# Preloading all eight x tiles, six of them into free ring space, and reordering the opening layer norm, modulation and transpose phase across the engines

A Trainium2 kernel in raw Bass, reviewed for correctness before it was run.

## The reference

~~~python
import jax, jax.numpy as jnp
from jax import lax
import numpy as np
D_MODEL = 1024
BATCH = 1
SEQ = 1024
DEPTH = 1
CHUNK = 64
HG_HEADS = 4
HG_DK = 128
HG_DV = 128
HG_QK_W = HG_HEADS * HG_DK
HG_V_W = HG_HEADS * HG_DV
ATT_HEADS = 8
ATT_KV_HEADS = 2
ATT_GROUP = ATT_HEADS // ATT_KV_HEADS
ATT_DH = 64
ATT_Q_W = ATT_HEADS * ATT_DH
ATT_KV_W = ATT_KV_HEADS * ATT_DH
WINDOW = 128
WINDOW_CHUNKS = WINDOW // CHUNK
MIX_W = HG_V_W + ATT_Q_W
IN_WIDTHS = (HG_QK_W, HG_QK_W, HG_V_W, HG_V_W, ATT_Q_W, ATT_KV_W, ATT_KV_W)
IN_DIM = sum(IN_WIDTHS)
IN_SPLITS = tuple(sum(IN_WIDTHS[:i + 1]) for i in range(len(IN_WIDTHS) - 1))
N_BUCKETS = 32
MAX_DISTANCE = 128
N_GROUPS = 4
EXPERTS_PER_GROUP = 8
N_EXPERTS = N_GROUPS * EXPERTS_PER_GROUP
TOP_K = 2
D_EXPERT = 512
EXPERT_BLOCK = 256
ALPHA = (2.0 * DEPTH) ** 0.25
BETA = (8.0 * DEPTH) ** -0.25
EPS = 1e-5
kernel_name = "hybrid_hgrn2_swa_sink_hmoe_block"
def _layer_norm(x, gain=None, bias=None):
    xf = x.astype(jnp.float32)
    mu = jnp.mean(xf, axis=-1, keepdims=True)
    var = jnp.mean(jnp.square(xf - mu), axis=-1, keepdims=True)
    y = (xf - mu) * lax.rsqrt(var + EPS)
    if gain is not None:
        y = y * gain.astype(jnp.float32) + bias.astype(jnp.float32)
    return y.astype(x.dtype)
def _t5_buckets():
    qpos = np.arange(CHUNK)[:, None]
    kpos = np.arange(WINDOW_CHUNKS * CHUNK)[None, :] - (WINDOW_CHUNKS - 1) * CHUNK
    n = qpos - kpos
    half = N_BUCKETS // 2
    ret = (n < 0).astype(np.int32) * half
    n = np.abs(n)
    max_exact = half // 2
    large = max_exact + (np.log(np.maximum(n, 1) / max_exact) / np.log(MAX_DISTANCE / max_exact)
                         * (half - max_exact)).astype(np.int32)
    large = np.minimum(large, half - 1)
    return (ret + np.where(n < max_exact, n, large)).astype(np.int32)
def _hgrn2(hq, hf, hi, hgate, lb, norm_g):
    B, S, _ = hq.shape
    n_c = S // CHUNK
    f = lb + (1.0 - lb) * jax.nn.sigmoid(hf.astype(jnp.float32))
    logf = jnp.log(f)
    k = 1.0 - f
    q = jax.nn.silu(hq.astype(jnp.float32))
    v = hi.astype(jnp.float32)
    def to_chunks(t, d):
        return t.reshape(B, n_c, CHUNK, HG_HEADS, d).transpose(1, 0, 3, 2, 4)
    xs = (to_chunks(q, HG_DK), to_chunks(k, HG_DK), to_chunks(v, HG_DV), to_chunks(logf, HG_DK))
    tril = jnp.tril(jnp.ones((CHUNK, CHUNK), dtype=bool))
    def step(state, inp):
        qc, kc, vc, lc = inp
        bcum = jnp.cumsum(lc, axis=2)
        diff = bcum[:, :, :, None, :] - bcum[:, :, None, :, :]
        decay = jnp.exp(jnp.where(tril[:, :, None], diff, -jnp.inf))
        scores = jnp.einsum('bhtd,bhsd,bhtsd->bhts', qc, kc, decay)
        o = (jnp.einsum('bhts,bhsv->bhtv', scores, vc)
             + jnp.einsum('bhtd,bhdv->bhtv', qc * jnp.exp(bcum), state))
        blast = bcum[:, :, -1:, :]
        state = (jnp.exp(blast[:, :, 0, :])[..., None] * state
                 + jnp.einsum('bhsd,bhsv->bhdv', kc * jnp.exp(blast - bcum), vc))
        return state, o
    s0 = jnp.zeros((B, HG_HEADS, HG_DK, HG_DV), jnp.float32)
    _, o = lax.scan(step, s0, xs)
    o = o.transpose(1, 0, 3, 2, 4).reshape(B, S, HG_HEADS, HG_DV)
    o = o * lax.rsqrt(jnp.mean(jnp.square(o), axis=-1, keepdims=True) + EPS) * norm_g.astype(jnp.float32)
    o = o.reshape(B, S, HG_V_W) * jax.nn.silu(hgate.astype(jnp.float32))
    return o.astype(hq.dtype)
def _swa_sink_attention(q, k, v, sinks, rel_bias):
    B, S = q.shape[0], q.shape[1]
    n_c = S // CHUNK
    band = WINDOW_CHUNKS * CHUNK
    qb = q.reshape(B, n_c, CHUNK, ATT_KV_HEADS, ATT_GROUP, ATT_DH)
    pad = ((0, 0), (WINDOW_CHUNKS - 1, 0), (0, 0), (0, 0), (0, 0))
    kc = jnp.pad(k.reshape(B, n_c, CHUNK, ATT_KV_HEADS, ATT_DH), pad)
    vc = jnp.pad(v.reshape(B, n_c, CHUNK, ATT_KV_HEADS, ATT_DH), pad)
    kb = jnp.concatenate([kc[:, j:j + n_c] for j in range(WINDOW_CHUNKS)], axis=2)
    vb = jnp.concatenate([vc[:, j:j + n_c] for j in range(WINDOW_CHUNKS)], axis=2)
    s = jnp.einsum('bcqhgd,bckhd->bhgcqk', qb, kb).astype(jnp.float32) * (ATT_DH ** -0.5)
    bias = rel_bias.astype(jnp.float32)[jnp.asarray(_t5_buckets())]
    bias = bias.transpose(2, 0, 1).reshape(ATT_KV_HEADS, ATT_GROUP, CHUNK, band)
    s = s + bias[None, :, :, None]
    valid = (jnp.arange(n_c)[:, None] + jnp.arange(band)[None, :] // CHUNK) >= (WINDOW_CHUNKS - 1)
    s = jnp.where(valid[:, None, :], s, -jnp.inf)
    sink = sinks.astype(jnp.float32).reshape(ATT_KV_HEADS, ATT_GROUP)[None, :, :, None, None, None]
    m = jnp.maximum(jnp.max(s, axis=-1, keepdims=True), sink)
    p = jnp.exp(s - m)
    p = p / (jnp.sum(p, axis=-1, keepdims=True) + jnp.exp(sink - m))
    o = jnp.einsum('bhgcqk,bckhd->bcqhgd', p.astype(v.dtype), vb)
    return o.reshape(B, S, ATT_Q_W)
def _mixer(h, w_in, b_in, w_out, lb, hg_norm, sinks, rel_bias):
    B, S, _ = h.shape
    z = h @ w_in + b_in
    hq, hf, hi, hg, aq, ak, av = jnp.split(z, IN_SPLITS, axis=-1)
    o_rec = _hgrn2(hq, hf, hi, hg, lb, hg_norm)
    o_att = _swa_sink_attention(aq.reshape(B, S, ATT_HEADS, ATT_DH),
                                ak.reshape(B, S, ATT_KV_HEADS, ATT_DH),
                                av.reshape(B, S, ATT_KV_HEADS, ATT_DH), sinks, rel_bias)
    return jnp.concatenate([o_rec, o_att], axis=-1) @ w_out
def _hier_moe(h, w_group, b_group, w_sub, b_sub, w1, w3, w2):
    B, S, D = h.shape
    T = B * S
    xt = h.reshape(T, D)
    g_logits = (xt @ w_group + b_group).astype(jnp.float32)
    p_group = jax.nn.softmax(g_logits, axis=-1)
    _, g_sel = lax.top_k(g_logits, 1)
    p_sel = jnp.take_along_axis(p_group, g_sel, axis=1)
    e_logits = (xt @ w_sub + b_sub).astype(jnp.float32).reshape(T, N_GROUPS, EXPERTS_PER_GROUP)
    e_logits = jnp.take_along_axis(e_logits, g_sel[:, :, None], axis=1)[:, 0]
    top_v, top_i = lax.top_k(e_logits, TOP_K)
    weights = p_sel * jax.nn.softmax(top_v, axis=-1)
    eid = (g_sel * EXPERTS_PER_GROUP + top_i).astype(jnp.int32)
    A = T * TOP_K
    e_flat = eid.reshape(A)
    t_flat = jnp.repeat(jnp.arange(T, dtype=jnp.int32), TOP_K)
    w_flat = weights.reshape(A)
    se, st, sw = lax.sort((e_flat, t_flat, w_flat), num_keys=1, is_stable=True)
    counts = jnp.zeros((N_EXPERTS,), jnp.int32).at[e_flat].add(1)
    pcounts = (counts + EXPERT_BLOCK - 1) // EXPERT_BLOCK * EXPERT_BLOCK
    pend = jnp.cumsum(pcounts)
    pstart = pend - pcounts
    start = jnp.cumsum(counts) - counts
    dest = pstart[se] + jnp.arange(A, dtype=jnp.int32) - start[se]
    P = A + N_EXPERTS * EXPERT_BLOCK
    n_blocks = P // EXPERT_BLOCK
    slot_tok = jnp.full((P,), T, jnp.int32).at[dest].set(st)
    slot_w = jnp.zeros((P,), jnp.float32).at[dest].set(sw)
    blk_e = jnp.minimum(jnp.searchsorted(pend, jnp.arange(n_blocks, dtype=jnp.int32) * EXPERT_BLOCK,
                                         side='right'), N_EXPERTS - 1).astype(jnp.int32)
    x_pad = jnp.concatenate([xt, jnp.zeros((1, D), xt.dtype)], axis=0)
    xb = x_pad[slot_tok].reshape(n_blocks, EXPERT_BLOCK, D)
    def expert_block(args):
        xblk, e = args
        hid = jax.nn.silu(xblk @ w1[e]) * (xblk @ w3[e])
        return hid @ w2[e]
    yb = lax.map(expert_block, (xb, blk_e)).reshape(P, D)
    out = jnp.zeros((T + 1, D), h.dtype).at[slot_tok].add(yb * slot_w[:, None].astype(h.dtype))[:T]
    return out.reshape(B, S, D)
def setup_inputs(seed: int = 0) -> dict:
    key = jax.random.key(seed)
    ks = jax.random.split(key, 24)
    L, D = DEPTH, D_MODEL
    def nrm(k, shape, scale):
        return jax.random.normal(k, shape, jnp.float32) * scale
    col_scale = jnp.concatenate([
        jnp.ones((2 * HG_QK_W,), jnp.float32), jnp.full((HG_V_W,), BETA, jnp.float32),
        jnp.ones((HG_V_W + ATT_Q_W + ATT_KV_W,), jnp.float32), jnp.full((ATT_KV_W,), BETA, jnp.float32)])
    return {
        "x": nrm(ks[0], (BATCH, SEQ, D), 1.0),
        "c": nrm(ks[1], (BATCH, D), 1.0),
        "w_in": nrm(ks[2], (L, D, IN_DIM), D ** -0.5) * col_scale,
        "b_in": nrm(ks[3], (L, IN_DIM), 0.02),
        "w_out": nrm(ks[4], (L, MIX_W, D), MIX_W ** -0.5) * BETA,
        "hg_lower": nrm(ks[5], (L + 1, HG_QK_W), 1.0),
        "hg_norm": 1.0 + nrm(ks[6], (L, HG_DV), 0.02),
        "attn_sinks": nrm(ks[7], (L, ATT_HEADS), 0.5),
        "rel_bias": nrm(ks[8], (N_BUCKETS, ATT_HEADS), 0.5),
        "ada_w": nrm(ks[9], (L, D, 6 * D), 0.5 * D ** -0.5),
        "ada_b": nrm(ks[10], (L, 6 * D), 0.02),
        "ln1_g": 1.0 + nrm(ks[11], (L, D), 0.02),
        "ln1_b": nrm(ks[12], (L, D), 0.02),
        "ln2_g": 1.0 + nrm(ks[13], (L, D), 0.02),
        "ln2_b": nrm(ks[14], (L, D), 0.02),
        "w_group": nrm(ks[15], (L, D, N_GROUPS), D ** -0.5),
        "b_group": nrm(ks[16], (L, N_GROUPS), 0.01),
        "w_sub": nrm(ks[17], (L, D, N_EXPERTS), D ** -0.5),
        "b_sub": nrm(ks[18], (L, N_EXPERTS), 0.01),
        "w1": nrm(ks[19], (L, N_EXPERTS, D, D_EXPERT), D ** -0.5),
        "w3": nrm(ks[20], (L, N_EXPERTS, D, D_EXPERT), D ** -0.5) * BETA,
        "w2": nrm(ks[21], (L, N_EXPERTS, D_EXPERT, D), D_EXPERT ** -0.5) * BETA,
    }
def reference(x, c, w_in, b_in, w_out, hg_lower, hg_norm, attn_sinks, rel_bias, ada_w, ada_b,
              ln1_g, ln1_b, ln2_g, ln2_b, w_group, b_group, w_sub, b_sub, w1, w3, w2):
    lower_bounds = jnp.cumsum(jax.nn.softmax(hg_lower.astype(jnp.float32), axis=0), axis=0)
    cond = jax.nn.silu(c)
    for l in range(DEPTH):
        mod = cond @ ada_w[l] + ada_b[l]
        sh1, sc1, gt1, sh2, sc2, gt2 = [m[:, None, :] for m in jnp.split(mod, 6, axis=-1)]
        h = _layer_norm(x) * (1.0 + sc1) + sh1
        mix = _mixer(h, w_in[l], b_in[l], w_out[l], lower_bounds[l], hg_norm[l], attn_sinks[l], rel_bias)
        x = _layer_norm(ALPHA * x + gt1 * mix, ln1_g[l], ln1_b[l])
        h = _layer_norm(x) * (1.0 + sc2) + sh2
        ffn = _hier_moe(h, w_group[l], b_group[l], w_sub[l], b_sub[l], w1[l], w3[l], w2[l])
        x = _layer_norm(ALPHA * x + gt2 * ffn, ln2_g[l], ln2_b[l])
    return x
_drawn_inputs = setup_inputs
def setup_inputs(seed=0):
    import zlib
    import numpy as np
    out = dict(_drawn_inputs(seed))
    spreads = {}
    factors = {'b_in': 8.0,
     'hg_lower': 8.0,
     'hg_norm': 38.069,
     'attn_sinks': 64.0,
     'rel_bias': 8.0,
     'ada_b': 7.154,
     'ln1_g': 7.925,
     'ln1_b': 8.016,
     'ln2_g': 7.618,
     'ln2_b': 7.876,
     'b_group': 64.0,
     'b_sub': 64.0,
     'w_group': 5.041,
     'w_sub': 5.306,
     'w1': 4.964,
     'w3': 4.593,
     'w2': 4.613}
    for name, (base, spread) in spreads.items():
        noise = np.random.default_rng([zlib.crc32(name.encode()), seed]).standard_normal(out[name].shape)
        drawn = base * np.exp(spread * noise) if base else spread * noise
        out[name] = __import__('jax').numpy.asarray(drawn.astype(out[name].dtype))
    for name, factor in factors.items():
        out[name] = (out[name] * factor).astype(out[name].dtype)
    return out
~~~

## The kernel before

This version passed the check below.

Parts that the change does not touch are left out, as marked.

~~~python
from contextlib import ExitStack
import numpy as np
import concourse.bass as bass
from concourse import mybir
P = 128
D = 1024
T = 1024
KD = D // P
NT = T // P
CHUNK = 64
HEADS = 4
HALF = 512
UNITS = HEADS * 2
LEVELS = [32, 16, 8, 4, 2, 1]
AH = 8
KVH = 2
GRP = 4
DH = 64
BAND = 192
DIFFS = 320
NG = 4
EPG = 8
DE = 512
BLK = 64
NE = 32
MAX_BLOCKS = 2 * T // BLK + NE
MAX_EXPERT = T // BLK
ALPHA = 2.0 ** 0.25
EPS = 1e-5
NEG = -1.0e30
SLOT = 4096
OUTS = [((1, 1024, 1024), "float32")]
def block_kernel(nc, x, c, w_in, b_in_row, b_in_cols, w_out, hg_lower_cols, hg_norm, attn_sinks, rel_bias,
# ... lines 34 to 36 left out
    ALU, ACT, AX = mybir.AluOpType, mybir.ActivationFunctionType, mybir.AxisListType
    ctx = ExitStack()
    with ctx:
        def sb(name, shape, dt=f32):
            return ctx.enter_context(nc.sbuf_tensor(name, shape, dt))
        def sem(name):
            return ctx.enter_context(nc.semaphore(name))
        ring = sb("ring", [P, 6 * SLOT])
        hx = sb("hx", [P, NT * D])
        area = sb("area", [P, 17792])
        cf = sb("cf", [P, 2 * P + MAX_BLOCKS + MAX_EXPERT + NT])
        masks = sb("masks", [P, 7 * P], u8)
        ones = sb("ones", [P, P])
        mean = sb("mean", [P, P])
# ... lines 51 to 55 left out
        def slot(s):
            return ring[:, s * SLOT:(s + 1) * SLOT]
        mixT = ring[:, 4 * SLOT:6 * SLOT].rearrange("p (m t) -> p m t", m=8)
        hT = hx[:, :].rearrange("p (k t) -> p k t", k=KD)
        x2 = hx[:, :].rearrange("p (t d) -> p t d", t=NT)
# ... lines 61 to 66 left out
            cut[0] += n
            assert cut[0] <= 17792, cut[0]
            return area[:, cut[0] - n:cut[0]]
        vtok = part(NT * 640).rearrange("p (t v) -> p t v", t=NT)
        kT = part(T)
        bias = part(AH * BAND).rearrange("p (h k) -> p h k", h=AH)
        sa_all = [part(64 + GRP * BAND) for _ in range(2)]
        ptp = part(GRP * CHUNK)
        pto = part(GRP * P)
        hg0 = cut[0]
        sg, fbuf, bcum, kbuf, score, qdec, kdec = (part(HALF) for _ in range(7))
        qbuf = [part(HALF) for _ in range(2)]
        ebuf = [part(HALF) for _ in range(2)]
        xbuf = [part(HALF) for _ in range(2)]
        state = part(8 * P).rearrange("p (c v) -> p c v", c=8)
        kdT, sq, rms = sa_all[0][:, 0:HALF], sa_all[1][:, 0:HALF], pto
        cut[0] = hg0
        xin = [part(D) for _ in range(2)]
        xn = [part(D) for _ in range(2)]
        acc = [part(HALF) for _ in range(2)]
        adarow = part(2048)
        trep = area[:, 0:AH * DIFFS].rearrange("p (h m) -> p h m", h=AH)
        wide_masks = area[:, 3072:3072 + 7 * P].bitcast(i32)
        relb = kT
        cond_wide = area[:, 4096:4096 + KD * P].rearrange("p (k m) -> p k m", k=KD)
        hirow = part(HALF)
        onehot = sa_all[1][:, 0:DIFFS]
        rowbuf = pto
        cut[0] = 0
        gt1 = part(D)
        g1, b1 = part(D), part(D)
        xr = [part(D) for _ in range(2)]
        rbuf = [part(D) for _ in range(2)]
        h2T = [part(D) for _ in range(2)]
        wr = part(KD * 36).rearrange("p (k n) -> p k n", k=KD)
# ... lines 102 to 116 left out
        g2, b2 = part(D), part(D)
        ya = [ring[:, t * D:(t + 1) * D] for t in range(NT)]
        yb = [ring[:, (NT + t) * D:(NT + t + 1) * D] for t in range(NT)]
        at = [0]
        def bit(*shape):
# ... lines 122 to 127 left out
            return v
        stats = bit(2, 12)
        mv = bit(2, 2)
        rstd = bit(2, 1)
        lowc = bit(2, HEADS)
        lowd = bit(HEADS)
# ... lines 134 to 136 left out
        norm, eps = bit(1), bit(1)
        rel_src = bit(AH)
        carry = bit(P)
        sink = bit(AH)
        mx = bit(2, GRP)
        sums, esink, rden = bit(2, GRP), bit(2, GRP), bit(2, GRP)
# ... lines 143 to 156 left out
        eix = sb("eix", [P, NT, 8], u32)
        sloti = sb("sloti", [P, 2, NT], i32)
        bitsi = sb("bitsi", [P, 2, NT], i32)
        yrowi = sb("yrowi", [P, 2, NT], i32)
        nblki = sb("nblki", [P, NE], i32)
        bendi = sb("bendi", [P, NE], i32)
        row0i = sb("row0i", [P, MAX_BLOCKS], i32)
        slot_tok = sb("slot_tok", [P, MAX_BLOCKS + 2], i32)
        pick = sb("pick", [P, 1], i32)
        ps = ctx.enter_context(nc.psum_tensor("ps", [P, 8 * 512], f32))
        def bank(b, n=1):
            return ps[:, b * 512:(b + n) * 512]
        diffs_d = nc.dram_tensor("diffs_d", [P, AH, DIFFS], f32).ap()
        gates_d = nc.dram_tensor("gates_d", [2, D], f32).ap()
        n2_d = nc.dram_tensor("n2_d", [T, D], f32).ap()
        y_d = nc.dram_tensor("y_d", [2 * T + BLK, D], f32).ap()
        piece_in = [sem(f"piece_in{s}") for s in range(5)]
        consts_in, cols_in, rows_in, x_in = sem("consts_in"), sem("cols_in"), sem("rows_in"), [sem("x_in0"), sem("x_in1")]
        set_up, filled = sem("set_up"), sem("filled")
        cond_in, cond_e, cond_ready = sem("cond_in"), sem("cond_e"), sem("cond_ready")
        xn_ready, xt_done, xt_evac = sem("xn_ready"), sem("xt_done"), sem("xt_evac")
        ada_summed, mod_done, mod_taken, mod_read, row_out = sem("ada_summed"), sem("mod_done"), sem("mod_taken"), sem("mod_read"), sem("row_out")
        lowexp = sem("lowexp")
        rel_rows, trep_done, trep_read, diffs_out, bias_in, bias_ready = (
            sem("rel_rows"), sem("trep_done"), sem("trep_read"), sem("diffs_out"), sem("bias_in"), sem("bias_ready"))
        v_done, v_evac = sem("v_done"), sem("v_evac")
        z_done, z_act, z_dve, z_sig, q_dec = (sem(n) for n in ("z_done", "z_act", "z_dve", "z_sig", "q_dec"))
        var_ready, rstd_ready, rms_ready = sem("var_ready"), sem("rstd_ready"), sem("rms_ready")
        o_scaled = sem("o_scaled")
        h_ready, xv_evac = sem("h_ready"), sem("xv_evac")
        row_ready, sa_clear = sem("row_ready"), sem("sa_clear")
        s_done, s_shift, p_exp, p_ready, pt_done, pt_evac, o_done, o_evac, sa_read = (sem(n) for n in (
            "s_done", "s_shift", "p_exp", "p_ready", "pt_done", "pt_evac", "o_done", "o_evac", "sa_read"))
        f_ready, lf_ready, scanned, e_in, e_out, x_ready, gram_done, gram_read = (sem(n) for n in (
            "f_ready", "lf_ready", "scanned", "e_in", "e_out", "x_ready", "gram_done", "gram_read"))
# ... lines 192 to 212 left out
        W_COL = {"hq": 0, "hf": 512, "hi": 1024, "hg": 1536, "aq": 2048, "kv": 2560}
        Z0 = 10
        Z_ALL = Z0 + 3 * UNITS
# ... lines 216 to 220 left out
            return slot(place[name][0])[:, 0:KD * n].rearrange("p (k f) -> p k f", k=KD)
        def halves(buf, w):
            v = buf.rearrange("p (n two w) -> p n two w", two=2, w=w)
            return v[:, :, 0, :], v[:, :, 1, :]
        w_in_v = w_in[0].rearrange("(p k) n -> p k n", p=P)
        ada_v = ada_w[0].rearrange("(p k) n -> p k n", p=P)
        block = ctx.enter_context(nc.Block())
        @block.sync
        def _(sp):
            def load(name, src, dst):
                s, n = place[name]
                sp.dma_start(dst, src).then_inc(piece_in[s], 16)
            def load_ada(n):
                load(f"ada{n}", ada_v[:, :, n * 512:(n + 1) * 512], view(f"ada{n}"))
            def load_z(name, n=512):
                load(name, w_in_v[:, :, W_COL[name]:W_COL[name] + n], view(name, n))
            for n in range(4):
                load_ada(n)
            sp.wait_ge(ada_summed, 1)
            load_z("kv", 256)
            sp.wait_ge(ada_summed, 2)
            load_z("aq")
            sp.wait_ge(ada_summed, 3)
            load_z("hi")
            sp.wait_ge(ada_summed, 4)
            load_ada(4)
            load_ada(5)
            for n in range(6, 12):
                sp.wait_ge(ada_summed, n - 1)
                load_ada(n)
            sp.wait_ge(z_done, Z0)
            load_z("hq")
            sp.wait_ge(ada_summed, 11)
            load_z("hf")
            sp.wait_ge(v_done, NT)
            load_z("hg")
            load("wo0", w_out[0, 0:512, :].rearrange("(m p) n -> p m n", p=P), slot(0).rearrange("p (m n) -> p m n", m=4))
            sp.wait_ge(z_done, Z_ALL - 2)
            wo1 = slot(3).rearrange("p (m n) -> p m n", m=4)
            for g in range(KVH):
                rows = w_out[0, 512 + g * 256:768 + g * 256, :].rearrange("(j p) n -> p j n", p=DH)
                sp.dma_start(wo1[g * DH:(g + 1) * DH, :, :], rows).then_inc(piece_in[3], 16)
            def load_gate_up(b, e):
                sp.dma_start(slot(W1[b]), w1[0][e].rearrange("o (p k) f -> (o p) (k f)", p=P)).then_inc(w1_in[b], 16)
                sp.dma_start(slot(W3[b]), w3[0][e].rearrange("o (p k) f -> (o p) (k f)", p=P)).then_inc(w3_in[b], 16)
            def load_down(b, e):
                sp.dma_start(slot(W2[b]).rearrange("p (k f) -> p k f", k=4),
                             w2[0][e].rearrange("o (k p) f -> (o p) k f", p=P)).then_inc(w2_in[b], 16)
            sp.wait_ge(z_done, Z_ALL)
            load_gate_up(0, slice(0, 1))
            sp.wait_ge(mix_done, NT)
            load_down(0, slice(0, 1))
            load_gate_up(1, slice(1, 2))
            load_down(1, slice(1, 2))
            sp.wait_ge(plan_ready, 1)
            with sp.Fori(1, NE // 2) as i:
                for b in range(2):
                    e = i * 2 + b
                    last = sp.value_load(bendi[0:1, bass.ds(e - 2, 1)], min_val=1, max_val=MAX_BLOCKS)
                    sp.wait_ge(gu_done[1], last)
                    load_gate_up(b, bass.ds(e, 1))
                    sp.wait_ge(y_done, last)
                    load_down(b, bass.ds(e, 1))
        @block.gpsimd
        def _(pool):
            for t in range(2):
                pool.dma_start(xin[t], x[0, t * P:(t + 1) * P, :]).then_inc(x_in[t], 16)
            nc.gpsimd.memset(ones[:], 1.0).then_inc(set_up, 1)
            nc.gpsimd.memset(keep[:], 1.0).then_inc(filled, 1)
            nc.gpsimd.memset(slot_tok[:, MAX_BLOCKS:], 0).then_inc(set_up, 1)
            nc.gpsimd.memset(eps, EPS)
            nc.gpsimd.memset(mean[:], 1.0 / P).then_inc(set_up, 1)
            pool.wait_ge(filled, 1)
            nc.gpsimd.memset(keep[:].rearrange("p (c s) -> p c s", s=CHUNK)[:, :, 0:1], 0.0).then_inc(set_up, 1)
            pool.wait_ge(set_up, 4)
            for t in range(2, NT):
                pool.wait_ge(xn_ready, t - 1)
                pool.dma_start(xin[t % 2], x[0, t * P:(t + 1) * P, :]).then_inc(x_in[t % 2], 16)
            pool.wait_ge(trep_read, AH)
            pool.dma_start(diffs_d, trep).then_inc(diffs_out, 16)
            pool.wait_ge(diffs_out, 16)
            skewed = bass.AP(tensor=diffs_d.tensor, offset=P - 1, ap=[[AH * DIFFS - 1, P], [DIFFS, AH], [1, BAND]])
            pool.dma_start(bias, skewed).then_inc(bias_in, 16)
            for r in range(4):
                pool.wait_ge(row_ready, r + 1)
                pool.dma_start(gates_d[r // 2:r // 2 + 1, (r % 2) * 512:(r % 2 + 1) * 512], rowbuf[0:1, :]).then_inc(row_out, 16)
            for b in range(2):
                pool.wait_ge(n2_out[b], 16 * NT // 2)
            def gather():
                nc.gpsimd.indirect_dma_start(
                    out=xg[0:BLK, :], out_offset=None, in_=n2_d,
                    in_offset=bass.IndirectOffsetOnAxis(ap=pick[0:BLK, 0:1], axis=0)).then_inc(xg_in, 16)
            pool.wait_ge(plan_ready, 1)
            total = pool.value_load(bendi[0:1, NE - 1:NE], min_val=1, max_val=MAX_BLOCKS)
            picks = pool.alloc_register("picks")
            pool.reg_mov(picks, 2)
            pool.wait_ge(table_ready, 1)
            nc.gpsimd.tensor_copy(pick[0:BLK], slot_tok[0:BLK, 0:1]).then_inc(pick_ready, 1)
            pool.wait_ge(pick_ready, 1)
            gather()
            with pool.Fori(0, total) as j:
                pool.wait_ge(xg_t, j + 1)
                nc.gpsimd.tensor_copy(pick[0:BLK], slot_tok[0:BLK, bass.ds(j + 1, 1)]).then_inc(pick_ready, 1)
                pool.wait_ge(pick_ready, picks)
                pool.reg_add(picks, picks, 1)
                gather()
            pool.wait_ge(blocks_out, 1)
            for t in range(NT):
                for ch, buf in enumerate((ya, yb)):
# ... lines 330 to 332 left out
            for t in range(NT):
                pool.wait_ge(gained, t + 1)
                nc.gpsimd.tensor_tensor(ya[t], ya[t], b2, ALU.add).then_inc(fin_ready, 1)
        @block.scalar
        def _(act):
            n_link = [0]
            def link(ins):
                n_link[0] += 1
                ins.then_inc(a_chain, 1)
                act.wait_ge(a_chain, n_link[0])
            n_norm = [0]
            def root(s):
                n_norm[0] += 1
                act.wait_ge(var_ready, n_norm[0])
                link(nc.scalar.activation(rstd[:, s, :], mv[:, s, 1:2], ACT.Ln, bias=eps))
                nc.scalar.activation(rstd[:, s, :], rstd[:, s, :], ACT.Exp, scale=-0.5).then_inc(rstd_ready, 1)
            def evac_x(t):
                act.wait_ge(xt_done, t + 1)
                nc.scalar.activation(hT[:, 0:4, t * P:(t + 1) * P],
# ... lines 352 to 359 left out
            act.dma_start(cond[:], c.rearrange("o (p k) -> (o p) k", p=P)).then_inc(cond_in, 16)
            act.dma_start(cf[:], c_f32).then_inc(consts_in, 16)
            act.dma_start(wide_masks, c_masks).then_inc(consts_in, 16)
            act.dma_start(onehot[0:32, :], c_onehot).then_inc(consts_in, 16)
            for kind in (0, 1, 3, 4):
                act.dma_start(adac[:, kind, :], ada_b[0, kind * D:(kind + 1) * D].rearrange("(p k) -> p k", p=P)).then_inc(cols_in, 16)
            act.dma_start(bcols, b_in_cols).then_inc(cols_in, 16)
            act.dma_start(lowc, hg_lower_cols.rearrange("p (r h) -> p r h", r=2)).then_inc(cols_in, 16)
            act.dma_start(norm, hg_norm[0].rearrange("(p o) -> p o", o=1)).then_inc(cols_in, 16)
            act.dma_start(sink, attn_sinks.broadcast_to([P, AH])).then_inc(rows_in, 16)
            act.dma_start(hirow, b_in_row[:, 0:HALF].broadcast_to([P, HALF])).then_inc(rows_in, 16)
            act.dma_start(carry, b_in_row[:, HALF:640].broadcast_to([P, P])).then_inc(rows_in, 16)
            act.dma_start(rel_src[0:32], rel_bias).then_inc(rows_in, 16)
            for i, kind in enumerate((2, 5)):
                act.dma_start(adarow[0:1, i * D:(i + 1) * D], ada_b[0:1, kind * D:(kind + 1) * D]).then_inc(rows_in, 16)
            act.wait_ge(set_up, 4)
            act.wait_ge(cond_in, 16)
            link(nc.scalar.activation(ecols[:, 0, :], cond[:], ACT.Exp, scale=-1.0))
            link(nc.scalar.activation(ecols[:, 0, :], ecols[:, 0, :], ACT.Ln, bias=ones[:, 0:1]))
            nc.scalar.activation(ecols[:, 0, :], ecols[:, 0, :], ACT.Exp, scale=-1.0).then_inc(cond_e, 1)
            root(0)
            root(1)
            act.wait_ge(lowexp, 1)
            nc.scalar.activation(lowc, lowc, ACT.Exp).then_inc(lowexp, 1)
            for t in range(2, NT + 2):
                evac_x(t - 2)
                if t < NT:
                    root(t % 2)
            act.wait_ge(mod_taken, 2)
            act.wait_ge(xt_evac, NT)
            for k in range(4):
                last = nc.scalar.activation(hT[:, k, :], hT[:, k, :], ACT.Identity, bias=modc[:, 0, k:k + 1], scale=modc[:, 1, k:k + 1])
            last.then_inc(h_ready, 1)
            for z in range(Z0):
                act.wait_ge(z_done, z + 1)
                half = z % 2
                dst = kT[:, half * HALF:(half + 1) * HALF] if z < 2 else mixT[:, 4 + (z - 2) // 2, half * HALF:(half + 1) * HALF]
                col = 20 if z < 2 else 16 + (z - 2) // 2
                nc.scalar.activation(dst, bank(z % 2), ACT.Identity, bias=bcols[:, col:col + 1]).then_inc(z_act, 1)
            def attn_exp(n):
                act.wait_ge(s_shift, n + 1)
                lo = CHUNK if n < 2 else 0
                v = sa_all[n % 2][:, 64:].rearrange("p (h k) -> p h k", h=GRP)[:, :, lo:]
                nc.scalar.activation(v, v, ACT.Exp)
                nc.scalar.activation(esink[:, n % 2, :], esink[:, n % 2, :], ACT.Exp).then_inc(p_exp, 1)
# ... lines 405 to 442 left out
            for period in range(UNITS + 1):
                u = period - 1
                for part3 in range(3):
# ... lines 446 to 450 left out
                    if part3 == 0:
# ... lines 452 to 469 left out
                        nc.scalar.activation(kdT, bank(2), ACT.Copy).then_inc(kdt_evac, 1)
                    elif part3 == 1:
                        for lv in (4, 5):
                            exp_level(u, lv)
# ... lines 474 to 487 left out
            for t in range(NT):
                root(0)
                root(1)
                act.wait_ge(n2_ready, t + 1)
                nc.scalar.activation(x2[:, t, :], x2[:, t, :], ACT.Copy, scale=ALPHA).then_inc(x2_scaled, 1)
# ... lines 493 to 535 left out
            for t in range(NT + 1):
                if t < NT:
                    root(t % 2)
                if t:
                    act.wait_ge(nmr_ready, t)
                    nc.scalar.activation(ya[t - 1], ya[t - 1], ACT.Identity, bias=nmr[:, (t - 1) % 2, :],
                                         scale=rstd[:, (t - 1) % 2, :]).then_inc(applied, 1)
            for t in range(NT):
                act.wait_ge(fin_ready, t + 1)
# ... lines 545 to 547 left out
        def _(dve):
            n_link = [0]
            def link(ins):
                n_link[0] += 1
                ins.then_inc(v_chain, 1)
                dve.wait_ge(v_chain, n_link[0])
            V = nc.vector
            n_norm = [0]
            def normalise(src, dst, s, done=None):
                V.bn_stats(stats[:, s, 0:6], src[:, 0:512])
                link(V.bn_stats(stats[:, s, 6:12], src[:, 512:1024]))
                V.bn_aggr(mv[:, s, :], stats[:, s, :]).then_inc(var_ready, 1)
                n_norm[0] += 1
                dve.wait_ge(var_ready, n_norm[0])
                dve.wait_ge(rstd_ready, n_norm[0])
                ins = V.tensor_scalar(dst, src, mv[:, s, 0:1], rstd[:, s, :], ALU.subtract, ALU.mult)
                if done is None:
                    link(ins)
                else:
                    ins.then_inc(done, 1)
            def layer_norm1(t):
                dve.wait_ge(x_in[t % 2], 16 * (t // 2 + 1))
                if t >= 2:
                    dve.wait_ge(xt_done, t - 1)
                normalise(xin[t % 2], xn[t % 2], t % 2, xn_ready)
            def ada_sum(n):
                arrived(dve, f"ada{n}")
                if n >= 2:
                    dve.wait_ge(mod_done, n - 1)
                a, w = acc[n % 2], view(f"ada{n}")
                link(V.tensor_scalar(a, w[:, 0, :], cond[:, 0:1], None, ALU.mult))
                for k in range(1, KD):
                    ins = V.scalar_tensor_tensor(a, w[:, k, :], cond[:, k:k + 1], a, ALU.mult, ALU.add)
                    if k < KD - 1:
                        link(ins)
                ins.then_inc(ada_summed, 1)
            def take_row(r):
                dve.wait_ge(mod_done, (5, 6, 11, 12)[r])
                if r:
                    dve.wait_ge(row_out, 16 * r)
                V.tensor_copy(rowbuf, bank(3)).then_inc(row_ready, 1)
            def evac_x(t):
                dve.wait_ge(xt_done, t + 1)
                V.tensor_copy(hT[:, 4:8, t * P:(t + 1) * P], bank(5 + 2 * (t % 2)).rearrange("p (k t) -> p k t", k=4)).then_inc(xv_evac, 1)
            def take_mod(n):
                kind, half = n // 2, n % 2
                dve.wait_ge(mod_done, n + 1)
                link(V.tensor_tensor(acc[half].rearrange("p (g k) -> p g k", k=KD),
                                     bank(2 + half).rearrange("p (g k) -> p g k", k=KD),
                                     ident[:, half * 64:(half + 1) * 64, None].broadcast_to([P, 64, KD]), ALU.mult))
                V.tensor_reduce(mods[:, half, :], acc[half].rearrange("p (g k) -> p k g", k=KD), AX.X, ALU.add).then_inc(ada_summed, 1)
                if half:
                    dve.wait_ge(ada_summed, n + 1)
                    link(V.tensor_tensor(modc[:, kind, :], mods[:, 0, :], mods[:, 1, :], ALU.add))
                    V.scalar_tensor_tensor(modc[:, kind, :], modc[:, kind, :], float(kind), adac[:, kind, :], ALU.add, ALU.add).then_inc(mod_taken, 1)
            dve.wait_ge(cond_in, 16)
            dve.wait_ge(cond_e, 1)
            link(V.tensor_tensor(cond[:], cond[:], ecols[:, 0, :], ALU.mult))
            V.tensor_copy(cond_wide, cond[:, :, None].broadcast_to([P, KD, P])).then_inc(cond_ready, 1)
            layer_norm1(0)
            layer_norm1(1)
            dve.wait_ge(cols_in, 16 * 7)
            link(V.tensor_tensor(lowd, lowc[:, 0, :], lowc[:, 1, :], ALU.max))
            V.tensor_tensor(lowc, lowc, lowd[:, None, :].broadcast_to([P, 2, HEADS]), ALU.subtract).then_inc(lowexp, 1)
            dve.wait_ge(lowexp, 2)
            link(V.tensor_tensor(lowd, lowc[:, 0, :], lowc[:, 1, :], ALU.add))
            link(V.reciprocal(lowd, lowd))
            link(V.tensor_tensor(lb, lowc[:, 0, :], lowd, ALU.mult))
            link(V.tensor_scalar(oml, lb, -1.0, 1.0, ALU.mult, ALU.add))
            link(V.tensor_scalar(nbcols, bcols, -1.0, None, ALU.mult))
            dve.wait_ge(rows_in, 16 * 6)
            dve.wait_ge(consts_in, 16 * 3)
            V.tensor_copy(masks[:], wide_masks)
            V.tensor_copy(relb[0:32, :].rearrange("b (h m) -> b h m", h=AH),
                          rel_src[0:32, :, None].broadcast_to([32, AH, P])).then_inc(rel_rows, 1)
            for n in range(4):
                for t in (2 * n, 2 * n + 1):
                    evac_x(t)
                    if t + 2 < NT:
                        layer_norm1(t + 2)
                take_mod(n)
                if n in (1, 2):
                    for h in range(4 * n - 4, 4 * n):
                        dve.wait_ge(trep_done, h + 1)
                        V.tensor_copy(trep[:, h, :], bank(h % 2)[:, 0:DIFFS]).then_inc(trep_read, 1)
            dve.wait_ge(mod_taken, 2)
            dve.wait_ge(xv_evac, NT)
            for k in range(4, KD):
                ins = V.tensor_scalar(hT[:, k, :], hT[:, k, :], modc[:, 1, k:k + 1], modc[:, 0, k:k + 1], ALU.mult, ALU.add)
            ins.then_inc(h_ready, 1)
            dve.wait_ge(bias_in, 16)
            V.memset(bias[0:CHUNK, :, P:BAND], NEG)
            V.memset(bias[CHUNK:P, :, 0:CHUNK], NEG).then_inc(bias_ready, 1)
            row = 0
            for n in range(4, 12):
                ada_sum(n)
                if n in (4, 5, 10, 11):
                    take_row(row)
                    row += 1
# ... lines 647 to 652 left out
            def attn_shift(n):
# ... lines 654 to 663 left out
                link(V.tensor_tensor(mx[:, n % 2, :], mx[:, n % 2, :], sink[:, g * GRP:(g + 1) * GRP], ALU.max))
                V.tensor_tensor(v, v, mx[:, n % 2, :, None].broadcast_to([P, GRP, BAND - lo]), ALU.subtract)
                V.tensor_tensor(esink[:, n % 2, :], sink[:, g * GRP:(g + 1) * GRP], mx[:, n % 2, :], ALU.subtract).then_inc(s_shift, 1)
            def attn_divide(n):
                i = n // 2
# ... lines 669 to 675 left out
            def level_exponent(u, lv):
# ... lines 677 to 680 left out
                if lv == 1:
                    dve.wait_ge(scanned, u + 1)
                V.tensor_tensor(elo, ref, lo, ALU.subtract)
                V.tensor_tensor(ehi, hi, ref, ALU.subtract).then_inc(e_in, 1)
            def level_factors(u, lv):
                w = LEVELS[lv]
# ... lines 687 to 695 left out
            def take_gram(u, s):
# ... lines 697 to 703 left out
                else:
                    dve.wait_ge(gram_read, 7 * u + s)
                    w = LEVELS[s - 1]
                    V.copy_predicated(sc.rearrange("p i (n two w) -> p i n two w", two=2, w=w)[:, :, :, 1, :],
                                      masks[:, s * P:(s + 1) * P].rearrange("p (n two w) -> p n two w", two=2, w=w)[:, None, :, 1, :]
                                      .broadcast_to([P, 4, P // 2 // w, w]),
                                      g[:, 0:2 * P].rearrange("p (i n w) -> p i n w", i=4, w=w)).then_inc(gram_read, 1)
# ... lines 711 to 746 left out
            for period in range(UNITS + 1):
                u = period - 1
                h = u // 2
                for part3 in range(3):
# ... lines 751 to 755 left out
                    if part3 == 0:
# ... lines 757 to 764 left out
                        V.tensor_tensor(kdec.rearrange("p (c s) -> p c s", s=CHUNK),
                                        b3[:, :, CHUNK - 1:CHUNK].broadcast_to([P, 8, CHUNK]), b3, ALU.subtract).then_inc(kd_in, 1)
                        dve.wait_ge(f_ready, u + 1)
                        level_exponent(u, 1)
# ... lines 769 to 784 left out
                        take_gram(u, 2)
                    elif part3 == 1:
                        dve.wait_ge(x_ready, 6 * u + 3)
                        level_exponent(u, 4)
# ... lines 789 to 818 left out
            for t in range(NT):
# ... lines 820 to 827 left out
                link(V.scalar_tensor_tensor(r, xr[t % 2], ALPHA, r, ALU.mult, ALU.add))
                normalise(r, x2[:, t, :], 0)
                link(V.tensor_tensor(x2[:, t, :], x2[:, t, :], g1, ALU.mult))
                link(V.tensor_tensor(x2[:, t, :], x2[:, t, :], b1, ALU.add))
                normalise(x2[:, t, :], r, 1, n2_ready)
                if t >= 2:
                    take_logits(t - 2)
            take_logits(NT - 2)
            take_logits(NT - 1)
            V.tensor_tensor(gexp, lg[:, :, 0:NG], gmax[:, :, 0:1].broadcast_to([P, NT, NG]), ALU.subtract).then_inc(rexp_in, 1)
            V.tensor_tensor(ex, emax[:, :, 1], emax[:, :, 0], ALU.subtract).then_inc(rexp_in, 1)
            for ch in range(2):
                link(V.tensor_copy(eidx[:, ch, :], eix[:, :, ch]))
# ... lines 841 to 856 left out
            link(V.tensor_tensor_scan(cend, ones[:, 0:NE], cnt, 0.0, ALU.mult, ALU.add))
            link(V.tensor_tensor(bstart, bend, nblk, ALU.subtract))
            link(V.tensor_tensor(cend, cend, cnt, ALU.subtract))
            link(V.scalar_tensor_tensor(shift, bstart, float(BLK), cend, ALU.mult, ALU.subtract))
            link(V.tensor_tensor(pos, bank(0)[:, 0:NT * NE].rearrange("p (t e) -> p t e", t=NT),
                                 cend[:, None, :].broadcast_to([P, NT, NE]), ALU.add))
# ... lines 863 to 875 left out
            link(V.tensor_copy(rowf, bitsi[:]))
            link(V.tensor_tensor(slotf, slotf, rowf, ALU.subtract))
            link(V.tensor_scalar(blkf, slotf, 1.0 / BLK, None, ALU.mult))
            flat = (lambda v: v.rearrange("p c t -> p (c t)"))
# ... lines 880 to 890 left out
            V.tensor_copy(slot_tok[0:BLK, 0:MAX_BLOCKS], bank(2)[0:BLK, 0:MAX_BLOCKS]).then_inc(table_ready, 1)
            link(V.scalar_tensor_tensor(padding[0:1], nblk[0:1], float(BLK), cnt[0:1], ALU.mult, ALU.subtract))
            link(V.tensor_tensor(blkcmp[0:1], iota[0:1, :, None].broadcast_to([1, MAX_BLOCKS, NE]),
                                 bend[0:1, None, :].broadcast_to([1, MAX_BLOCKS, NE]), ALU.is_ge))
            link(V.tensor_tensor(blkcmp[0:1], blkcmp[0:1], padding[0:1, None, :].broadcast_to([1, MAX_BLOCKS, NE]), ALU.mult))
            link(V.tensor_reduce(row0f[0:1], blkcmp[0:1], AX.X, ALU.add))
            link(V.scalar_tensor_tensor(row0f[0:1], iota[0:1], float(BLK), row0f[0:1], ALU.mult, ALU.subtract))
            V.tensor_copy(row0i[0:1], row0f[0:1]).then_inc(rows_ready, 1)
            dve.wait_ge(rexp_out, 2)
# ... lines 900 to 920 left out
            dve.wait_ge(xg_in, total * 16 + 16)
            V.memset(stats[:, 0, 0:1], 0.0).then_inc(blocks_out, 1)
            dve.wait_ge(x2_scaled, NT)
            dve.wait_ge(blocks_out, 1)
            def combine(t):
# ... lines 926 to 928 left out
                link(V.scalar_tensor_tensor(f, yb[t], wb[:, t:t + 1], f, ALU.mult, ALU.add))
                V.bn_stats(stats[:, s, 0:6], f[:, 0:512])
                link(V.bn_stats(stats[:, s, 6:12], f[:, 512:1024]))
                if t >= 2:
                    dve.wait_ge(applied, t - 1)
                V.bn_aggr(mv[:, s, :], stats[:, s, :]).then_inc(var_ready, 1)
                n_norm[0] += 1
            def deviation(t):
                s = t % 2
                dve.wait_ge(rstd_ready, n_norm[0] - (t < NT - 1))
                V.scalar_tensor_tensor(nmr[:, s, :], mv[:, s, 0:1], -1.0, rstd[:, s, :], ALU.mult, ALU.mult).then_inc(nmr_ready, 1)
            def gain(t):
                dve.wait_ge(applied, t + 1)
# ... lines 942 to 951 left out
        def _(pe):
            M = nc.tensor.matmul
# ... lines 954 to 958 left out
            def transpose_x(t):
                pe.wait_ge(xn_ready, t + 1)
                if t >= 2:
                    pe.wait_ge(xt_evac, t - 1)
                    pe.wait_ge(xv_evac, t - 1)
                transposes(xn[t % 2], bank(4 + 2 * (t % 2), 2), KD, KD).then_inc(xt_done, 1)
            def reduce_mod(n):
                pe.wait_ge(ada_summed, n + 1)
                kind, half = n // 2, n % 2
                if kind in (2, 5):
                    r = {4: 0, 5: 1, 10: 2, 11: 3}[n]
                    if r:
                        pe.wait_ge(row_ready, r)
                    M(bank(3), lhsT=ones[:], rhs=acc[n % 2], start=True, stop=False)
                    last = M(bank(3), lhsT=ones[0:1, :], rhs=adarow[0:1, r * 512:(r + 1) * 512], start=False, stop=True)
                else:
                    v = acc[n % 2].rearrange("p (m k) -> p k m", k=KD)
                    for k in range(KD):
                        last = M(bank(2)[half * 64:half * 64 + 64, kind * KD + k:kind * KD + k + 1],
                                 lhsT=v[:, k, :], rhs=ones[:, 0:1], start=True, stop=True)
                last.then_inc(mod_done, 1)
            pe.wait_ge(consts_in, 16 * 3)
            pe.wait_ge(set_up, 4)
            def product_mod(n):
                arrived(pe, f"ada{n}")
                if n >= 2:
                    pe.wait_ge(ada_summed, n - 1)
                for k in range(KD):
                    last = M(bank(2 + n % 2), lhsT=cond_wide[:, k, :], rhs=view(f"ada{n}")[:, k, :], start=(k == 0), stop=(k == KD - 1))
                last.then_inc(mod_done, 1)
            def bias_row(h):
                if h >= 2:
                    pe.wait_ge(trep_read, h - 1)
                M(bank(h % 2)[:, 0:DIFFS], lhsT=relb[0:32, h * P:(h + 1) * P], rhs=onehot[0:32, :], start=True, stop=True).then_inc(trep_done, 1)
            transpose_x(0)
            transpose_x(1)
            pe.wait_ge(cond_ready, 1)
            for n in range(4):
                product_mod(n)
                if n in (1, 2):
                    pe.wait_ge(rows_in, 16 * 6)
                    pe.wait_ge(rel_rows, 1)
                    for h in range(4 * n - 4, 4 * n):
                        bias_row(h)
                for t in (2 * n + 2, 2 * n + 3):
                    if t < NT:
                        transpose_x(t)
            pe.wait_ge(h_ready, 2)
            pe.wait_ge(trep_read, AH)
            def z_free(z):
                if z >= 2:
                    pe.wait_ge(z_act, z - 1)
                    turn = z - 2 - Z0
                    if turn >= 1:
                        pe.wait_ge(z_dve, 2 * (turn // 3) + turn % 3)
            def z_steps(z, stationary, half, ks):
                for k in ks:
                    last = M(bank(z % 2), lhsT=stationary[:, k], rhs=hT[:, k, half * HALF:(half + 1) * HALF],
                             start=(k == 0), stop=(k == KD - 1))
                if ks[-1] == KD - 1:
                    last.then_inc(z_done, 1)
            for z in range(Z0):
                z_free(z)
                if z == 0:
# ... lines 1023 to 1068 left out
            def gram(u, s):
# ... lines 1070 to 1075 left out
                if s >= 2:
                    pe.wait_ge(gram_read, 7 * u + s - 1)
                elif u:
                    pe.wait_ge(gram_read, 7 * u)
                n = P if s == 0 else P // 2
# ... lines 1081 to 1147 left out
            for period in range(UNITS + 1):
                u = period - 1
                for part3 in range(3):
# ... lines 1151 to 1154 left out
                    for quarter in range(4):
# ... lines 1156 to 1160 left out
                        if step in (0, 1, 2):
                            gram(u, step)
                        elif step == 3:
                            decayed_keys(u)
                        elif step == 4:
                            gram(u, 3)
                        elif step == 5:
                            state_updates(u)
                        elif step in (6, 7, 8):
                            gram(u, step - 2)
                        elif step == 10:
                            head_product(u)
                        elif step == 11:
                            mean_square(u)
            pe.wait_ge(head_out, UNITS)
# ... lines 1176 to 1286 left out
def kernel(**inputs):
# ... lines 1288 to 1308 left out
    for name, a in given.items():
        arrays[f"in_{name}"] = a
        args.append(nc.dram_tensor(f"in_{name}", a.shape, mybir.dt.from_np(a.dtype), kind="ExternalInput").ap())
    args.append(nc.dram_tensor("out_0", OUTS[0][0], mybir.dt.float32, kind="ExternalOutput").ap())
# ... lines 1313 to 1316 left out
~~~

## The change

The opening phase should no longer wait on x tiles loaded two at a time. All eight tiles are issued from the sync queue, interleaved with the first four `ada` pieces; six of them land in ring space that is not yet used. The layer norm is split into `norm_stats` and `norm_apply`, so the statistics of one tile overlap the root of another. The first modulation product moves ahead of the transposes, and the waits for constants and row inputs move later, so that TensorE and VectorE start sooner.

~~~diff
--- before.py
+++ after.py
@@ -80,9 +80,9 @@
         xbuf = [part(HALF) for _ in range(2)]
         state = part(8 * P).rearrange("p (c v) -> p c v", c=8)
         kdT, sq, rms = sa_all[0][:, 0:HALF], sa_all[1][:, 0:HALF], pto
         cut[0] = hg0
-        xin = [part(D) for _ in range(2)]
+        xin = [part(D) for _ in range(2)] + [ring[:, 4 * SLOT + t * D:4 * SLOT + (t + 1) * D] for t in range(NT - 2)]
         xn = [part(D) for _ in range(2)]
         acc = [part(HALF) for _ in range(2)]
         adarow = part(2048)
         trep = area[:, 0:AH * DIFFS].rearrange("p (h m) -> p h m", h=AH)
@@ -170,9 +170,9 @@
         gates_d = nc.dram_tensor("gates_d", [2, D], f32).ap()
         n2_d = nc.dram_tensor("n2_d", [T, D], f32).ap()
         y_d = nc.dram_tensor("y_d", [2 * T + BLK, D], f32).ap()
         piece_in = [sem(f"piece_in{s}") for s in range(5)]
-        consts_in, cols_in, rows_in, x_in = sem("consts_in"), sem("cols_in"), sem("rows_in"), [sem("x_in0"), sem("x_in1")]
+        consts_in, cols_in, rows_in, x_in = sem("consts_in"), sem("cols_in"), sem("rows_in"), [sem(f"x_in{t}") for t in range(NT)]
         set_up, filled = sem("set_up"), sem("filled")
         cond_in, cond_e, cond_ready = sem("cond_in"), sem("cond_e"), sem("cond_ready")
         xn_ready, xt_done, xt_evac = sem("xn_ready"), sem("xt_done"), sem("xt_evac")
         ada_summed, mod_done, mod_taken, mod_read, row_out = sem("ada_summed"), sem("mod_done"), sem("mod_taken"), sem("mod_read"), sem("row_out")
@@ -234,8 +234,10 @@
                 load(f"ada{n}", ada_v[:, :, n * 512:(n + 1) * 512], view(f"ada{n}"))
             def load_z(name, n=512):
                 load(name, w_in_v[:, :, W_COL[name]:W_COL[name] + n], view(name, n))
             for n in range(4):
+                for t in (2 * n, 2 * n + 1):
+                    sp.dma_start(xin[t], x[0, t * P:(t + 1) * P, :]).then_inc(x_in[t], 16)
                 load_ada(n)
             sp.wait_ge(ada_summed, 1)
             load_z("kv", 256)
             sp.wait_ge(ada_summed, 2)
@@ -243,8 +245,9 @@
             sp.wait_ge(ada_summed, 3)
             load_z("hi")
             sp.wait_ge(ada_summed, 4)
             load_ada(4)
+            sp.wait_ge(xn_ready, NT)
             load_ada(5)
             for n in range(6, 12):
                 sp.wait_ge(ada_summed, n - 1)
                 load_ada(n)
@@ -282,21 +285,16 @@
                     sp.wait_ge(y_done, last)
                     load_down(b, bass.ds(e, 1))
         @block.gpsimd
         def _(pool):
-            for t in range(2):
-                pool.dma_start(xin[t], x[0, t * P:(t + 1) * P, :]).then_inc(x_in[t], 16)
             nc.gpsimd.memset(ones[:], 1.0).then_inc(set_up, 1)
             nc.gpsimd.memset(keep[:], 1.0).then_inc(filled, 1)
             nc.gpsimd.memset(slot_tok[:, MAX_BLOCKS:], 0).then_inc(set_up, 1)
             nc.gpsimd.memset(eps, EPS)
             nc.gpsimd.memset(mean[:], 1.0 / P).then_inc(set_up, 1)
             pool.wait_ge(filled, 1)
             nc.gpsimd.memset(keep[:].rearrange("p (c s) -> p c s", s=CHUNK)[:, :, 0:1], 0.0).then_inc(set_up, 1)
             pool.wait_ge(set_up, 4)
-            for t in range(2, NT):
-                pool.wait_ge(xn_ready, t - 1)
-                pool.dma_start(xin[t % 2], x[0, t * P:(t + 1) * P, :]).then_inc(x_in[t % 2], 16)
             pool.wait_ge(trep_read, AH)
             pool.dma_start(diffs_d, trep).then_inc(diffs_out, 16)
             pool.wait_ge(diffs_out, 16)
             skewed = bass.AP(tensor=diffs_d.tensor, offset=P - 1, ap=[[AH * DIFFS - 1, P], [DIFFS, AH], [1, BAND]])
@@ -376,16 +374,16 @@
             act.wait_ge(cond_in, 16)
             link(nc.scalar.activation(ecols[:, 0, :], cond[:], ACT.Exp, scale=-1.0))
             link(nc.scalar.activation(ecols[:, 0, :], ecols[:, 0, :], ACT.Ln, bias=ones[:, 0:1]))
             nc.scalar.activation(ecols[:, 0, :], ecols[:, 0, :], ACT.Exp, scale=-1.0).then_inc(cond_e, 1)
-            root(0)
-            root(1)
+            for t in range(3):
+                root(t % 2)
             act.wait_ge(lowexp, 1)
             nc.scalar.activation(lowc, lowc, ACT.Exp).then_inc(lowexp, 1)
-            for t in range(2, NT + 2):
-                evac_x(t - 2)
-                if t < NT:
-                    root(t % 2)
+            for t in range(NT):
+                evac_x(t)
+                if t + 3 < NT:
+                    root((t + 3) % 2)
             act.wait_ge(mod_taken, 2)
             act.wait_ge(xt_evac, NT)
             for k in range(4):
                 last = nc.scalar.activation(hT[:, k, :], hT[:, k, :], ACT.Identity, bias=modc[:, 0, k:k + 1], scale=modc[:, 1, k:k + 1])
@@ -564,13 +562,20 @@
                 if done is None:
                     link(ins)
                 else:
                     ins.then_inc(done, 1)
-            def layer_norm1(t):
-                dve.wait_ge(x_in[t % 2], 16 * (t // 2 + 1))
+            def norm_stats(t):
+                dve.wait_ge(x_in[t], 16)
+                V.bn_stats(stats[:, t % 2, 0:6], xin[t][:, 0:512])
+                link(V.bn_stats(stats[:, t % 2, 6:12], xin[t][:, 512:1024]))
+                V.bn_aggr(mv[:, t % 2, :], stats[:, t % 2, :]).then_inc(var_ready, 1)
+                n_norm[0] += 1
+            def norm_apply(t):
+                dve.wait_ge(rstd_ready, t + 1)
                 if t >= 2:
                     dve.wait_ge(xt_done, t - 1)
-                normalise(xin[t % 2], xn[t % 2], t % 2, xn_ready)
+                V.tensor_scalar(xn[t % 2], xin[t], mv[:, t % 2, 0:1], rstd[:, t % 2, :], ALU.subtract, ALU.mult).then_inc(xn_ready, 1)
+                dve.wait_ge(xn_ready, t + 1)
             def ada_sum(n):
                 arrived(dve, f"ada{n}")
                 if n >= 2:
                     dve.wait_ge(mod_done, n - 1)
@@ -603,10 +608,15 @@
             dve.wait_ge(cond_in, 16)
             dve.wait_ge(cond_e, 1)
             link(V.tensor_tensor(cond[:], cond[:], ecols[:, 0, :], ALU.mult))
             V.tensor_copy(cond_wide, cond[:, :, None].broadcast_to([P, KD, P])).then_inc(cond_ready, 1)
-            layer_norm1(0)
-            layer_norm1(1)
+            norm_stats(0)
+            norm_stats(1)
+            for t in range(2):
+                dve.wait_ge(var_ready, t + 1)
+                norm_apply(t)
+                if t == 0:
+                    norm_stats(2)
             dve.wait_ge(cols_in, 16 * 7)
             link(V.tensor_tensor(lowd, lowc[:, 0, :], lowc[:, 1, :], ALU.max))
             V.tensor_tensor(lowc, lowc, lowd[:, None, :].broadcast_to([P, 2, HEADS]), ALU.subtract).then_inc(lowexp, 1)
             dve.wait_ge(lowexp, 2)
@@ -614,20 +624,24 @@
             link(V.reciprocal(lowd, lowd))
             link(V.tensor_tensor(lb, lowc[:, 0, :], lowd, ALU.mult))
             link(V.tensor_scalar(oml, lb, -1.0, 1.0, ALU.mult, ALU.add))
             link(V.tensor_scalar(nbcols, bcols, -1.0, None, ALU.mult))
-            dve.wait_ge(rows_in, 16 * 6)
-            dve.wait_ge(consts_in, 16 * 3)
-            V.tensor_copy(masks[:], wide_masks)
-            V.tensor_copy(relb[0:32, :].rearrange("b (h m) -> b h m", h=AH),
-                          rel_src[0:32, :, None].broadcast_to([32, AH, P])).then_inc(rel_rows, 1)
             for n in range(4):
+                take_mod(n)
                 for t in (2 * n, 2 * n + 1):
                     evac_x(t)
+                    if t + 3 < NT:
+                        norm_stats(t + 3)
                     if t + 2 < NT:
-                        layer_norm1(t + 2)
-                take_mod(n)
-                if n in (1, 2):
+                        dve.wait_ge(var_ready, t + 3)
+                        norm_apply(t + 2)
+                if n == 0:
+                    dve.wait_ge(rows_in, 16 * 6)
+                    dve.wait_ge(consts_in, 16 * 3)
+                    V.tensor_copy(masks[:], wide_masks)
+                    V.tensor_copy(relb[0:32, :].rearrange("b (h m) -> b h m", h=AH),
+                                  rel_src[0:32, :, None].broadcast_to([32, AH, P])).then_inc(rel_rows, 1)
+                elif n < 3:
                     for h in range(4 * n - 4, 4 * n):
                         dve.wait_ge(trep_done, h + 1)
                         V.tensor_copy(trep[:, h, :], bank(h % 2)[:, 0:DIFFS]).then_inc(trep_read, 1)
             dve.wait_ge(mod_taken, 2)
@@ -976,11 +990,11 @@
                     for k in range(KD):
                         last = M(bank(2)[half * 64:half * 64 + 64, kind * KD + k:kind * KD + k + 1],
                                  lhsT=v[:, k, :], rhs=ones[:, 0:1], start=True, stop=True)
                 last.then_inc(mod_done, 1)
-            pe.wait_ge(consts_in, 16 * 3)
-            pe.wait_ge(set_up, 4)
             def product_mod(n):
+                if n == 0:
+                    pe.wait_ge(cond_ready, 1)
                 arrived(pe, f"ada{n}")
                 if n >= 2:
                     pe.wait_ge(ada_summed, n - 1)
                 for k in range(KD):
@@ -989,21 +1003,21 @@
             def bias_row(h):
                 if h >= 2:
                     pe.wait_ge(trep_read, h - 1)
                 M(bank(h % 2)[:, 0:DIFFS], lhsT=relb[0:32, h * P:(h + 1) * P], rhs=onehot[0:32, :], start=True, stop=True).then_inc(trep_done, 1)
-            transpose_x(0)
-            transpose_x(1)
-            pe.wait_ge(cond_ready, 1)
             for n in range(4):
                 product_mod(n)
+                if n == 0:
+                    pe.wait_ge(consts_in, 16 * 3)
+                    pe.wait_ge(set_up, 4)
+                transpose_x(2 * n)
+                transpose_x(2 * n + 1)
                 if n in (1, 2):
                     pe.wait_ge(rows_in, 16 * 6)
                     pe.wait_ge(rel_rows, 1)
                     for h in range(4 * n - 4, 4 * n):
                         bias_row(h)
-                for t in (2 * n + 2, 2 * n + 3):
-                    if t < NT:
-                        transpose_x(t)
+            pe.wait_ge(trep_read, AH)
             pe.wait_ge(h_ready, 2)
             pe.wait_ge(trep_read, AH)
             def z_free(z):
                 if z >= 2:
~~~

## The check

The check is the build for the chip, then a run in the instruction-level simulator with its race detector on. The run must end, and the outputs must be finite and agree with the reference within bounds. The ways it can end:

A. it passes
B. a data race: two accesses to the same memory (SBUF, PSUM or DRAM) that nothing orders, a PSUM bank conflict among them
C. a semaphore race: a wait that different increments can meet, or an increment or clear that is not ordered with a wait and can change what the wait sees
D. deadlock or hang: instructions wait on each other for ever, whether the build finds the cycle, the simulator stops, or the run times out
E. NaN or inf turns up in an output or on the way
F. wrong values: finite, but they differ from the reference by more than the check allows
G. a read of memory that was never written or still holds another tile's data, or an access out of bounds
H. the build refuses the kernel: no space, an operand or instruction that the hardware rules do not allow, or a check of the builder such as low-precision accumulation
I. the chip stops the program with an error

## The review, before the run

**New x buffers.** `xin[2..7]` occupy ring columns 16384 to 22528, inside the ring's 24576. That is all of slot 4 plus the `mixT` rows m=4 and 5 in slot 5.
- The load order implies that `ada5` is slot 4's first piece. `sp.wait_ge(xn_ready, NT)` precedes it, and DVE has read every tile by then.
- ACT first writes `mixT` rows 4 and up after `z_done`. PE reaches that only past `h_ready` 2, which DVE raises after all eight applies. Safe.
- Each tile has its own `x_in[t]`, raised once to 16, so no wait can be met by another tile's DMA.

**Statistics pipeline.** `norm_stats(t+3)` overwrites the `stats` and `mv` last used by tile t+1.
- `norm_apply(t+1)` has by then waited `rstd_ready` t+2, so ACT has read `mv`. It also waits its own `xn_ready`, so the DVE read is over.
- The preceding `var_ready` wait covers the read of `stats`.
- `rstd` of one parity is rewritten only after `var_ready` t+4, which follows that apply. Safe.
- ACT runs 3 + 5 = 8 roots against 8 `var_ready` increments. `n_norm` is 8 on both engines afterwards, so later phases stay aligned.

**Buffer `xn` and PSUM.** `norm_apply(t)` waits `xt_done` t-1, so the transpose of t-2 has finished. `transpose_x(t)` waits both evacuation counts at t-1 on banks 4 to 7. `product_mod(2)` and `product_mod(3)` wait `ada_summed` 1 and 2 before reusing banks 2 and 3. `bias_row` keeps banks 0 and 1.

**Deadlock.**
- PE runs product 0, transposes 0 and 1, product 1, transposes 2 and 3, then bias rows.
- DVE runs `take_mod(0)`, evacuations 0 and 1 with applies 2 and 3, `rel_rows`, then `take_mod(1)`.
- `transpose_x(2)` needs `xn_ready` 3, which comes in DVE's n=0 trip. `bias_row(0)` needs `rel_rows`, which comes at the end of that trip.
- SP issues all x tiles and `ada0` to `ada3` without a wait. No cycle found. The doubled `trep_read` wait is harmless.

**Constants: the place to trust least.** `take_mod` multiplies by `ident[:, half * 64:(half + 1) * 64, None]`. `ident` is evidently part of `cf`, loaded by `act.dma_start(cf[:], c_f32).then_inc(consts_in, 16)`; its definition is in the omitted lines, but PE's `consts_in` wait guards the transposes that use it.

Before the change, DVE ran `dve.wait_ge(consts_in, 16 * 3)` ahead of the loop. PE also waited on it before any product. Both waits have moved:
- DVE now waits inside `if n == 0`, after `take_mod(0)`.
- PE now waits after `product_mod(0)`.

What orders `take_mod(0)` is therefore `mod_done` 1. Behind that stand `cond_ready`, the arrival of `ada0`, and through `cond_ready` only `cond_in`, `cond_e` and `set_up`. DVE itself has also passed `x_in[0..2]`, `rstd_ready`, `cols_in` 112 and `lowexp` 2. None of these carries the completion of the `cf` DMA.

The `cols_in` loads are issued later on the same ACT queue. The Trainium skill's "DMA: Bandwidth & Descriptors" page says completion on one issuing engine is not FIFO, so `cols_in` proves nothing about `cf`. The kernel's per-slot semaphores (`piece_in[s]`, `w1_in[b]`, `x_in[t]`) follow the same view.

The read of `ident` by `take_mod(0)` is therefore unordered with the DMA write of `cf`. In simulated time `cf` is small (344 columns) and should land well before the 2 MiB `ada0`, so the values would probably be right and no NaN seen. The race detector is what should object. Later trips come after DVE's own wait and are safe.

**Other.** The `masks` and `relb` copies still follow their waits. `product_mod(0)` needs neither `ident` nor `ones`. The layer norm arithmetic is unchanged. The main doubt is whether the detector treats one queue's DMAs as ordered.

A 0.17, B 0.73, C 0.03, D 0.02, E 0.01, F 0.01, G 0.02, H 0.01, I 0.00

Forecast: B

## The result

The version passed the check.

## Which parts matter

Each of these was run through the same check:

- the change without its part at lines 84 to 174 (from `xin = [part(D) for _ in range(2)]`) of the kernel before: was refused by the build ("IndexError: list index out of range /   line 1327, in kernel: block_kernel(nc, *args) /   line 228, in block_kernel: @block.sync")
- the change without its part at lines 980 to 1005 (from `pe.wait_ge(consts_in, 16 * 3)`) of the kernel before: passed the check

## Why

**Constants read by the first modulation step.** `take_mod(0)` multiplies by `ident`, and DVE's `dve.wait_ge(consts_in, 16 * 3)` now comes after it. If `ident` lies in `cf` (its definition is left out), the likely cover is `dve.wait_ge(cols_in, 16 * 7)`, which DVE passes before the loop.

- ACT issues `act.dma_start(cf[:], c_f32)` first and the seven `cols_in` loads later on the same queue: four `adac`, then `bcols`, `lowc` and `norm`.
- The four `adac` loads carry `(p k) -> p k` with p=P, so the slowest dimension is 128. By the Trainium skill's "DMA: Bandwidth & Descriptors" page such a copy runs on all 16 engines, and each engine's semaphore increment lands only after that engine's earlier writes.
- A count of 112 needs every one of those increments. On that reading `cols_in` at 112 also proves that `cf` has landed.

The run with the old PE block is informative. There PE waits on `consts_in` before any product, so `mod_done` covers `take_mod(0)` too. The full version lacks that path and passes as well, so PE's early wait is not needed for the check to pass.

A small slip would remove the cover: issuing `cf` after the column loads, or dropping the `cols_in` wait (not run).

**x tiles in the ring.** Tiles 2 to 7 take columns 16384 to 22528: all of slot 4, then `mixT` rows 4 and 5.
- Each tile has its own `x_in[t]`, so `dve.wait_ge(x_in[t], 16)` can be met by no other load.
- `sp.wait_ge(xn_ready, NT)` stands before `load_ada(5)`, which by the load order is the first piece in slot 4.
- `ada_summed` 4, awaited just before `load_ada(4)`, comes from `take_mod(3)`. DVE runs that after the apply of tile 7, in trip n=2, so the `xn_ready` wait repeats an order already present.
- ACT writes `mixT` rows 4 and up only after `h_ready` 2, which needs DVE's increment, raised later still.

Without the part that lengthens `xin` and `x_in`, the build stopped with "IndexError: list index out of range". That shows only that the other parts need the longer lists.

**Statistics of two parities.** `norm_stats(t + 3)` reuses the `stats` and `mv` of tile t+1.
- Before it, `norm_apply(t + 1)` has waited on `rstd_ready` t+2, so ACT has read `mv`. It then ends with `dve.wait_ge(xn_ready, t + 1)`, so the apply itself is over.
- ACT rewrites an `rstd` parity only after the next `var_ready` of that parity, which DVE raises after the apply.

**Counts.** ACT runs three roots, then five in its loop while `t + 3 < NT`: eight against eight `var_ready`. Two roots up front with the same loop would give seven. By the waits alone, DVE would then stop in trip n=2 at the apply of tile 7, waiting for `rstd_ready` 8, while ACT cannot get past its evacuations, since `xt_done` 8 needs that apply (not run).

**Order of engines.** In PE's trip n=1, `product_mod(1)` precedes `transpose_x(2)`, which needs `xn_ready` 3. DVE raises that in its trip n=0. DVE's `take_mod(1)`, at the start of trip n=1, waits on PE for `mod_done` 2, which `product_mod(1)` raises. `rel_rows` comes at the end of DVE's n=0 trip, which waits for nothing from PE's trip n=1, so PE's wait before its first `bias_row` is met. No cycle appears.

**Not settled.** No run shows which rule the race detector applies to DMAs of one queue. Nor do the printed lines show where `ident` comes from.

## On a chip

The order of the `cf` load before `take_mod(0)` on a chip rests on the skill's account of strongly ordered semaphore writes and on the `adac` loads using all 16 engines, as their 128-row shape implies. The simulator pass does not measure this, and no chip run is shown.

## The review in hindsight

The review checked the tile buffers, parities, counts and engine order, and these held. The step that fails on the reading above is "completion on one issuing engine is not FIFO, so `cols_in` proves nothing about `cf`". That applied a warning about a later DMA on few engines without checking how many engines these loads use.

The same page says that an engine's increment lands after that engine's earlier writes. The code shows `cf` issued before the `adac` loads, whose outer dimension is P=128. Full completion of a 16-engine load therefore covers the earlier load.

The review did find the right place to distrust and named a doubt that no run has settled, "whether the detector treats one queue's DMAs as ordered". It gave a pass only 0.17, resting B on the general rule.

## What to carry to other kernels

When a wait on a load moves later, list every semaphore that the reader has already passed and ask which loads were queued behind the one in question. A later DMA on the same queue covers an earlier one only if its full count includes an increment from every engine that the earlier one used, so work out the engine count from the outermost dimensions larger than 1 on both sides, and prefer a wait on the earlier load's own semaphore, which needs no such argument. When a pipeline's prologue grows, recount the prologue plus the loop trips on both engines.
